# A change to a kernel

A Trainium2 kernel in Tile. Each change is traced through the code before it is run; then its result is given, and at the end why.

## The inputs

From the reference program:

~~~python
D_MODEL = 1024
BATCH = 1
SEQ = 256
DEPTH = 2
MIX_WIDTH = 2 * D_MODEL
HEAD_DIM = 128
HGRN_WIDTH = MIX_WIDTH // 2
NSA_WIDTH = MIX_WIDTH - HGRN_WIDTH
HGRN_HEADS = HGRN_WIDTH // HEAD_DIM
NSA_HEADS = NSA_WIDTH // HEAD_DIM
NSA_KV_GROUPS = 2
NSA_HEADS_PER_GROUP = NSA_HEADS // NSA_KV_GROUPS
KV_WIDTH = NSA_KV_GROUPS * HEAD_DIM
N_BRANCHES = 3
HGRN_CHUNK = 64
CMP_BLOCK = 32
CMP_STRIDE = 16
SEL_BLOCK = 64
N_SELECT = 16
WINDOW = 512
Q_BLOCK = 128
ROPE_THETA = 500000.0
ROT_DIM = HEAD_DIM // 4
NORM_EPS = 1e-6
FORCE_SCORE = 1e4
IN_SPLITS = (HGRN_WIDTH, HGRN_WIDTH, HGRN_WIDTH, HGRN_WIDTH,
             NSA_WIDTH, KV_WIDTH, KV_WIDTH, KV_WIDTH, KV_WIDTH, KV_WIDTH, KV_WIDTH,
             NSA_HEADS * N_BRANCHES, NSA_WIDTH)
IN_COLS = sum(IN_SPLITS)
kernel_name = "hgrn2_nsa_parallel_hybrid"
_drawn_inputs = setup_inputs
def setup_inputs(seed: int = 0) -> dict:
    key = jax.random.key(seed)
    k = jax.random.split(key, 16)
    def nrm(kk, shape, scale):
        return jax.random.normal(kk, shape, jnp.float32) * scale
    L, D = CMP_BLOCK, HEAD_DIM
    return {
        "x": nrm(k[0], (BATCH, SEQ, D_MODEL), 1.0),
        "pre_norm": 1.0 + nrm(k[1], (DEPTH, D_MODEL), 0.02),
        "post_norm": 1.0 + nrm(k[2], (DEPTH, D_MODEL), 0.02),
        "w_in": nrm(k[3], (DEPTH, D_MODEL, IN_COLS), D_MODEL ** -0.5),
        "hgrn_lb_logits": nrm(k[4], (DEPTH, HGRN_WIDTH), 0.5),
        "hgrn_out_norm": 1.0 + nrm(k[5], (DEPTH, HEAD_DIM), 0.02),
        "cmp_pos_k": nrm(k[6], (DEPTH, L, D), 0.1),
        "cmp_w1_k": nrm(k[7], (DEPTH, L * D, D), (L * D) ** -0.5),
        "cmp_b1_k": nrm(k[8], (DEPTH, D), 0.01),
        "cmp_w2_k": nrm(k[9], (DEPTH, D, D), D ** -0.5),
        "cmp_pos_v": nrm(k[10], (DEPTH, L, D), 0.1),
        "cmp_w1_v": nrm(k[11], (DEPTH, L * D, D), (L * D) ** -0.5),
        "cmp_b1_v": nrm(k[12], (DEPTH, D), 0.01),
        "cmp_w2_v": nrm(k[13], (DEPTH, D, D), D ** -0.5),
        "w_out": nrm(k[14], (DEPTH, MIX_WIDTH, D_MODEL), MIX_WIDTH ** -0.5),
    }
def setup_inputs(seed=0):
    import zlib
    import numpy as np
    out = dict(_drawn_inputs(seed))
    spreads = {}
    factors = {'cmp_pos_k': 8.0, 'cmp_b1_k': 64.0, 'cmp_b1_v': 8.0}
    for name, (base, spread) in spreads.items():
        noise = np.random.default_rng([zlib.crc32(name.encode()), seed]).standard_normal(out[name].shape)
        drawn = base * np.exp(spread * noise) if base else spread * noise
        out[name] = __import__('jax').numpy.asarray(drawn.astype(out[name].dtype))
    for name, factor in factors.items():
        out[name] = (out[name] * factor).astype(out[name].dtype)
    return out
~~~

## The kernel

This version passes the check below. Parts that the changes do not touch are left out, as marked.

~~~python
import heapq
import numpy as np
from contextlib import ExitStack
import concourse.bass as bass
import concourse.tile as tile
import concourse.bacc as bacc
from concourse import mybir
from concourse.bass_utils import run_bass_kernel_spmd
F32 = mybir.dt.float32
F32R = mybir.dt.float32r
U8 = mybir.dt.uint8
BF = mybir.dt.bfloat16
AF = mybir.ActivationFunctionType
OP = mybir.AluOpType
AX = mybir.AxisListType
D = 1024
T = 256
DEPTH = 2
HD = 128
NH = 8
G = 2
KT = D // 128
NT = T // 128
NCMP = 15
RH = 16
EPS = 1e-6
NEG = -1e30
C_HQ, C_HF, C_HI, C_HZ, C_NQ = 0, 1024, 2048, 3072, 4096
C_KC, C_KS, C_KW, C_NG, C_NZ = 5120, 5632, 6144, 6656, 6680
SCALE = HD ** -0.5
LEVELS = (1, 2, 4, 8, 16, 32)
CTW = 544
SAFE = 1e-35
UW = 1072
RING = 8
LAG = 6.0
CS = (0.0, 3.0)
CP = (2.0, 3.0)
L1 = (1.5, 1.5)
L2 = (2.5, 4.0)
L3 = 3.0
LQ = 4.0
LK = 8.0
LH = 10.0
PW = 7.0
PS = 48.0
def shape_tables():
    def rope(pos, scale):
        inv = np.float32(500000.0) ** (np.float32(-2.0) * np.arange(RH, dtype=np.float32) / np.float32(32))
        ang = pos.astype(np.float32)[:, None] * inv.astype(np.float32)[None, :]
        c = np.cos(ang.astype(np.float64)).astype(np.float32)
        s = np.sin(ang.astype(np.float64)).astype(np.float32)
        return np.concatenate([c, c, -s, s], axis=1) * np.float32(scale)
    t = np.arange(T)
    j = np.arange(128)
    parts = [np.eye(128, dtype=np.float32)]
    for scale in (SCALE, 1.0):
        r = rope(t, scale)
        parts.append(r[:128])
        parts.append(r[128:])
    e = 16 * np.arange(NCMP) + 31
    rc = np.zeros((128, 64), np.float32)
    rc[:NCMP] = rope(e, 1.0)
    parts.append(rc)
    for a in range(NT):
        cm = np.where(e[None, :] <= (a * 128 + j)[:, None], 0.0, NEG)
        parts.append(np.concatenate([cm, np.full((128, 1), NEG / 10)], axis=1).astype(np.float32))
    sel = np.zeros((128, 2, 30), np.float32)
    for part in range(2):
        for a in range(2):
            for g in range(G):
                for n in range(NCMP):
                    sel[34 * part + 16 * g + n + a, a, 15 * g + n] = 1.0
            sel[34 * part + 32 + a, a, :] = 1.0
    parts.append(sel.reshape(128, 60))
    f = np.concatenate(parts, axis=1).astype(np.float32)
    f = np.ascontiguousarray(np.pad(f, ((0, 0), (0, CTW - f.shape[1]))))
    causal = np.where(j[None, :] <= j[:, None], 0.0, NEG).astype(np.float32)
    block = ((j[:, None] // 64 == j[None, :] // 64) & (j[:, None] <= j[None, :])).astype(np.float32)
    f2 = np.ascontiguousarray(np.concatenate([causal, block], axis=1))
    ms = []
    for b in LEVELS:
        tt = np.concatenate([np.arange(x + b, x + 2 * b) for x in range(0, 128, 2 * b)])
        ms.append((j[:, None] // (2 * b) == tt[None, :] // (2 * b)) & (j[:, None] % (2 * b) < b))
    m = np.ascontiguousarray(np.concatenate(ms, axis=1).astype(np.float32))
    return f, f2, m
def build(ctx, tc, A, out):
    nc = tc.nc
    V, S, P = nc.vector, nc.scalar, nc.tensor
    cp = ctx.enter_context(tc.tile_pool(name="cp", bufs=1))
    wp = ctx.enter_context(tc.tile_pool(name="wp", bufs=1))
    sp = ctx.enter_context(tc.tile_pool(name="sp", bufs=2))
    pp = ctx.enter_context(tc.tile_pool(name="pp", bufs=1, space=bass.MemoryType.PSUM))
    def bank(tag, bufs):
        return pp.tile([128, 512], F32, name="ps_" + tag, tag=tag, bufs=bufs)
    def mmb():
        return bank("mm", 3)
    def sb_():
        return bank("s", 2)
    def tb():
        return bank("t", 2)
    def ob():
        return bank("o", 1)
    clock, heap, count = [0.0], [], [0]
    def later(lag, fn, ch):
        heapq.heappush(heap, (clock[0] + lag, count[0], ch, fn))
        count[0] += 1
    def tick(us):
        clock[0] += us
        while heap and heap[0][0] <= clock[0]:
            heapq.heappop(heap)[3]()
    def flush(*chs):
        while any(h[2] in chs for h in heap):
            due = min(h for h in heap if h[2] in chs)
            heap.remove(due)
            heapq.heapify(heap)
            due[3]()
    def quad(a, g, dt):
        return wp.tile([128, 4, 128], dt, name="q%d%d" % (a, g), tag="q%d%d" % (a, g), bufs=1)
    def slot(tag, dt=F32):
        return wp.tile([128, 1088 if tag in ("N0", "N1") else 1024], dt, name="s" + tag, tag=tag, bufs=1)
    def small(shape, nm, bufs=2):
        return sp.tile(shape, F32, name=nm, tag=nm, bufs=bufs)
    dp = ctx.enter_context(tc.tile_pool(name="dp", bufs=1, space=bass.MemoryType.DRAM))
    xs = dp.tile([T, D], F32, name="xs")
    def load_x(l, tiles=range(NT), parts=1):
        src = A["x"][0] if l == 0 else xs
        r = []
        n = D // parts
        for a in tiles:
            t = slot("B%d" % (2 + a))[:, :D]
            for q in range(parts):
                nc.sync.dma_start(out=t[:, q * n:(q + 1) * n], in_=src[a * 128:(a + 1) * 128, q * n:(q + 1) * n])
            r.append(t)
        return r
    def load_bc(tag, src, l):
        g = slot(tag)[:, :D]
        nc.sync.dma_start(out=g, in_=src[l:l + 1, :].to_broadcast([128, D]))
        return g
    def in_group(l, c0, n):
        w = A["w_in"][l].rearrange("(k p) n -> p k n", p=128)
        return [(w[:, 2 * u:2 * u + 2, c0:c0 + n], (2, n)) for u in range(KT // 2)]
    def in_pairs(l, c0):
        w = A["w_in"][l].rearrange("(k p) n -> p k n", p=128)
        return [(w[:, 4 * u:4 * u + 4, c0 + 256 * h:c0 + 256 * h + 256], (4, 256)) for h in range(2) for u in range(2)]
    def cmp_units(l, nm):
        w = A[nm][l].rearrange("(a r d) o -> d r a o", a=2, r=16)
        return [(w[:, 4 * u:4 * u + 4], (4, 2, 128)) for u in range(4)]
    def out_units(l):
        w = A["w_out"][l].rearrange("(k p) n -> p k n", p=128)
        return [(w[:, k, :], (D,)) for k in range(2 * KT)]
    plan = []
    for l in range(DEPTH):
        plan += in_group(l, C_NQ, 512) + in_group(l, C_NQ + 512, 512)
        plan += in_pairs(l, C_HF) + in_pairs(l, C_HF + 512)
        plan += in_pairs(l, C_KC) + in_group(l, C_KW, 536) + cmp_units(l, "cmp_w1_k")
        plan += in_group(l, C_KS, 512) + cmp_units(l, "cmp_w1_v")
        plan += in_pairs(l, C_HQ) + in_pairs(l, C_HQ + 512)
        plan += in_group(l, C_HI, 512) + in_group(l, C_HI + 512, 512)
        plan += in_group(l, C_HZ, 512) + in_group(l, C_HZ + 512, 512)
        plan += in_pairs(l, C_NZ) + in_pairs(l, C_NZ + 512)
        plan += out_units(l)
    class Ring:
        def __init__(self):
            self.made, self.taken, self.used = [], 0, 0
            self.split, self.lag = [], 0.0
        def convert(self, n):
            while len(self.split) < n:
                raw, hi, lo, shaped = self.made[len(self.split)]
                S.copy(out=hi, in_=raw)
                V.tensor_tensor(out=lo, in0=raw, in1=hi.bitcast(F32), op=OP.subtract)
                self.split.append((shaped(hi), shaped(lo)))
        def fill(self, n=RING):
            while len(self.made) < min(len(plan), self.used + n):
                src, dims = plan[len(self.made)]
                w = int(np.prod(dims))
                self.convert(len(self.made) - 2)
                raw = wp.tile([128, UW], F32, name="raw", tag="raw", bufs=3)[:, :w]
                hi = wp.tile([128, UW], F32R, name="whi", tag="whi", bufs=RING)[:, :w]
                lo = wp.tile([128, UW], F32R, name="wlo", tag="wlo", bufs=RING)[:, :w]
# ... lines 181 to 194 left out
                else:
                    self.convert(len(self.made))
        def take(self, n):
            self.convert(self.taken + n)
            r = self.split[self.taken:self.taken + n]
            assert len(r) == n
            self.taken += n
            return r
        def done(self, n):
            self.used += n
            self.fill()
    ct = cp.tile([128, CTW], F32, name="ct")
# ... lines 207 to 212 left out
    cm3 = cp.tile([128, 384], BF, name="cm3")
    posh = cp.tile([128, 128], F32R, name="posh")
    posl = cp.tile([128, 128], F32R, name="posl")
    colT = cp.tile([128, 32], F32, name="colT")
    lb = cp.tile([128, 2, NH], F32, name="lb")
    w2 = cp.tile([128, 2, 128], F32, name="w2")
    eps_t = cp.tile([128, 1], F32, name="eps_t")
    eps_w = cp.tile([128, 1], F32, name="eps_w")
    pat = cp.tile([128, 1024], U8, name="pat")
    mask64 = cp.tile([128, 128], U8, name="mask64")
    fl = cp.tile([128, DEPTH * 2], F32, name="fl")
    act3 = cp.tile([128, G, 96], F32, name="act3")
    pcs = cp.tile([128, 4, 96], F32, name="pcs")
    ATt = cp.tile([128, 2048], F32, name="ATt")
    AT = [ATt[:, 1024 * i:1024 * (i + 1)].rearrange("p (x t) -> p x t", x=8) for i in range(2)]
    kTh = cp.tile([128, G, 528], F32R, name="kTh")
    kTl = cp.tile([128, G, 528], F32R, name="kTl")
    def consts():
        nc.sync.dma_start(out=ct, in_=A["ct"])
    def consts2():
        rows = sp.tile([128, 128], F32, name="rows", tag="st", bufs=2)
        prow = sp.tile([128, 128], F32, name="prow", tag="st", bufs=2)
        m2 = sp.tile([128, 256], F32, name="m2", tag="st", bufs=2)
# ... lines 236 to 250 left out
        ps = tb()
        P.transpose(out=ps[:, 0:128], in_=prow, identity=ident)
        P.transpose(out=ps[:, 128:256], in_=rows, identity=ident)
        V.tensor_copy(out=posh, in_=ps[:, 0:128])
        V.tensor_tensor(out=posl, in0=ps[:, 0:128], in1=posh.bitcast(F32), op=OP.subtract)
        V.tensor_copy(out=colT, in_=ps[:, 128:160])
        V.tensor_copy(out=mask64, in_=m2[:, 128:256])
        V.tensor_copy(out=cm3[:, 128:256], in_=m2[:, 0:128])
# ... lines 259 to 264 left out
        V.tensor_tensor(out=m, in0=z0, in1=z1, op=OP.max)
        V.tensor_tensor(out=e[:, 0, :], in0=z0, in1=m, op=OP.subtract)
        V.tensor_tensor(out=e[:, 1, :], in0=z1, in1=m, op=OP.subtract)
        S.activation(out=e, in_=e, func=AF.Exp)
        V.tensor_tensor(out=s, in0=e[:, 0, :], in1=e[:, 1, :], op=OP.add)
        V.reciprocal(out=s, in_=s)
        V.tensor_tensor(out=e, in0=e, in1=s[:, None, :].to_broadcast([128, 2, NH]), op=OP.mult)
        V.tensor_tensor(out=s, in0=e[:, 0, :], in1=e[:, 1, :], op=OP.add)
        V.tensor_tensor(out=s, in0=s, in1=e[:, 0, :], op=OP.subtract)
        V.tensor_scalar(out=lb[:, 0, :], in0=s, scalar1=0.0, scalar2=None, op0=OP.max)
        V.tensor_scalar(out=lb[:, 1, :], in0=lb[:, 0, :], scalar1=-1.0, scalar2=1.0, op0=OP.mult, op1=OP.add)
    Hhi = cp.tile([128, NT, KT, 128], F32R, name="Hhi")
    Hlo = cp.tile([128, NT, KT, 128], F32R, name="Hlo")
    N = [None, None]
    qlo = cp.tile([128, NT, NH, 128], F32R, name="qlo")
    Qh, OT = {}, {}
    vhi = cp.tile([128, NT, 2, T], F32R, name="vhi")
    vlo = cp.tile([128, NT, 2, T], F32R, name="vlo")
    vcs = cp.tile([128, G, HD], F32R, name="vcs")
    gt = cp.tile([128, NT, NH, 3], F32, name="gt")
    def rstd_of(ss, n, width, nm):
        r = small([128, width], nm)
        S.activation(out=r, in_=ss, func=AF.Sqrt, bias=eps_t, scale=1.0 / n)
        V.reciprocal(out=r, in_=r)
        return r
    def norm_in(xa, a, gpre, tag, lag):
# ... lines 291 to 295 left out
        V.tensor_tensor(out=ss[:, 0:1], in0=ss[:, 0:1], in1=ss[:, 1:2], op=OP.add)
# ... lines 297 to 312 left out
        else:
            turn_h()
    def mm_a(ps, un, u, a, c, n):
        for i in range(2):
            k = 2 * u + i
            hh, hl = Hhi[:, a, k, :], Hlo[:, a, k, :]
            wh = un[0][:, i, c:c + n]
            P.matmul(out=ps, lhsT=hh, rhs=wh, start=k == 0, stop=False)
            P.matmul(out=ps, lhsT=hl, rhs=wh, start=False, stop=False)
        for i in range(2):
            P.matmul(out=ps, lhsT=Hhi[:, a, 2 * u + i, :], rhs=un[1][:, i, c:c + n], start=False,
                     stop=2 * u + i == KT - 1)
        tick(6 * n / 2400.0)
    def mm_b(ps, un, u, c):
        for i in range(4):
            k = 4 * u + i
            hh, hl = Hhi[:, :, k, :], Hlo[:, :, k, :]
            wh, wl = (t[:, i, c:c + 128] for t in un)
            P.matmul(out=ps, lhsT=wh, rhs=hh, start=k == 0, stop=False)
            P.matmul(out=ps, lhsT=wh, rhs=hl, start=False, stop=False)
            P.matmul(out=ps, lhsT=wl, rhs=hh, start=False, stop=k == KT - 1)
            if i % 2:
                tick(6 * 256 / 2400.0)
    def rope(dst, src, tab, n, scale, rows=128):
        t = small([128, n, 32], "rt%d" % n)[:rows]
        S.activation(out=dst[:, :, 32:], in_=src[:, :, 32:], func=AF.Copy, scale=scale)
        c = tab[:rows, None, 0:32].to_broadcast([rows, n, 32])
        s0 = tab[:rows, None, 32:48].to_broadcast([rows, n, 16])
        s1 = tab[:rows, None, 48:64].to_broadcast([rows, n, 16])
        V.tensor_tensor(out=t, in0=src[:, :, 0:32], in1=c, op=OP.mult)
        V.tensor_tensor(out=dst[:, :, 0:16], in0=src[:, :, 16:32], in1=s0, op=OP.mult)
        V.tensor_tensor(out=dst[:, :, 16:32], in0=src[:, :, 0:16], in1=s1, op=OP.mult)
        V.tensor_tensor(out=dst[:, :, 0:32], in0=dst[:, :, 0:32], in1=t, op=OP.add)
    def a_pair(ring, evac, lag):
        units, ps = [], {}
        for n in range(8 + lag):
            for a, i in ((0, n), (1, n - lag)):
                if not 0 <= i < 8:
                    continue
                if a == 0:
                    units += ring.take(1)
                g, u = divmod(i, 4)
                if u == 0:
                    ps[a, g] = mmb()
                mm_a(ps[a, g], units[i], u, a, 0, 512)
                if a:
                    ring.done(1)
                if u == 3:
                    evac(a, g, ps[a, g])
    def b_group(ring, evac):
        for hp in range(2):
            un = ring.take(2)
            ps = mmb()
            for i in range(2):
                for u in range(2):
                    mm_b(ps[:, i * 256:(i + 1) * 256], un[u], u, i * 128)
                    if i:
                        ring.done(1)
            evac(hp, ps)
    def nq_evac(a, g, ps):
        st = sp.tile([128, 4, 128], F32, name="st", tag="st", bufs=2)
# ... lines 374 to 402 left out
    def nsplit():
        for a in range(NT):
            for g in range(2):
                zv = OT[a, g]
                hi, lo = Hhi[:, a, 4 * g:4 * g + 4, :], Hlo[:, a, 4 * g:4 * g + 4, :]
                S.copy(out=hi, in_=zv)
                V.tensor_tensor(out=lo, in0=zv, in1=hi.bitcast(F32), op=OP.subtract)
    def kcvc(l, ring):
        kcs = []
        def evac(i, ps):
            KC = slot("N%d" % i, F32R).rearrange("p (r c) -> p r c", c=68)
            src = ps.rearrange("p (g m r) -> p g m r", g=2, r=16)
            hi = KC[:, :, 0:32].rearrange("p r (g m) -> p g m r", g=2)
            lo = KC[:, :, 34:66].rearrange("p r (g m) -> p g m r", g=2)
            for g in range(G):
                S.copy(out=hi[:, g], in_=src[:, g])
                V.tensor_tensor(out=lo[:, g], in0=src[:, g], in1=hi[:, g].bitcast(F32), op=OP.subtract)
            for c0, p_ in ((32, posh), (66, posl)):
                pv = p_[:, (2 * i + l) * 32:(2 * i + l + 1) * 32].rearrange("p (a r) -> p r a", a=2)
                V.tensor_copy(out=KC[:, :, c0:c0 + 2], in_=pv.bitcast(F32))
            kcs.append(KC)
        b_group(ring, evac)
        return kcs
    def compress(l, i, ring, KC):
        un = ring.take(4)
        yp = sb_()
        for r in range(16):
            wh, wl = (t[:, r % 4].rearrange("p a o -> p (a o)") for t in un[r // 4])
            P.matmul(out=yp[0:68, 0:256], lhsT=KC[:, r, :], rhs=wh, start=r == 0, stop=False)
            P.matmul(out=yp[0:68, 0:256], lhsT=KC[:, r, :], rhs=wl, start=False, stop=r == 15)
            if r % 4 == 3:
                ring.done(1)
            tick(2 * 256 / 2400.0)
        ys = small([128, 256], "st")
        act = small([128, 30], "ca")
        S.copy(out=ys[0:68], in_=yp[0:68, 0:256])
        def sums():
            y1 = tb()
            for a in range(2):
                P.matmul(out=y1[:, 0:30], lhsT=ys[0:68, a * 128:(a + 1) * 128], rhs=sel[0:68, a, :],
                         start=a == 0, stop=a == 1)
            S.activation(out=act, in_=y1[:, 0:30], func=AF.Silu, bias=colT[:, 2 * i + l:2 * i + l + 1])
            if i:
                S.activation(out=eps_w, in_=act[:, 0:1], func=AF.Exp, scale=0.0)
                a3 = act3.rearrange("p g (c n) -> p g c n", c=3)
                S.copy(out=a3[:, :, :, 0:NCMP], in_=act.rearrange("p (g n) -> p g n", g=2)[:, :, None, :]
                       .to_broadcast([128, 2, 3, NCMP]))
            later(L2[i], second, "c")
        def second():
            y2 = tb()
            n = 96 if i else NCMP
            for g in range(G):
                lhs = act3[:, g, :] if i else act[:, g * 15:(g + 1) * 15]
                P.matmul(out=y2[0:n, g * 128:(g + 1) * 128], lhsT=lhs, rhs=w2[:, i, :], start=True, stop=True)
            y2v = y2[0:n, 0:256].rearrange("p (g d) -> p g d", g=2)
            if i:
                S.copy(out=vcs[0:96], in_=y2v)
                V.tensor_tensor(out=vcs[32:64], in0=y2v[32:64], in1=vcs[32:64].bitcast(F32), op=OP.subtract)
                return
            kst = sp.tile([128, 2, 128], F32, name="kst", tag="st", bufs=2)
            rope(kst[0:NCMP], y2v, rope_c, 2, 1.0, NCMP)
            def third():
                tp = tb()
                for g in range(G):
                    P.transpose(out=tp[:, g * 128:g * 128 + NCMP], in_=kst[0:NCMP, g, :],
                                identity=ident[0:NCMP, 0:NCMP])
                split_k(256, NCMP, tp.rearrange("p (g n) -> p g n", g=4)[:, 0:2, 0:NCMP])
            later(L3, third, "c")
        later(L1[i], sums, "c")
    def split_k(o, n, src):
        S.copy(out=kTh[:, :, o:o + n], in_=src)
        V.tensor_tensor(out=kTl[:, :, o:o + n], in0=src, in1=kTh[:, :, o:o + n].bitcast(F32), op=OP.subtract)
    KOFF = ((128, 0), (272, 400))
    def keys(a, br, ps):
        kst = sp.tile([128, 2, 128], F32, name="kst", tag="st", bufs=2)
        rope(kst, ps.rearrange("p (g d) -> p g d", g=2), rope_k[a], 2, 1.0)
        def turn_k():
            tp = tb()
            for g in range(G):
                P.transpose(out=tp[:, g * 128:(g + 1) * 128], in_=kst[:, g, :], identity=ident)
            o = KOFF[br][a]
            split_k(o, 128, tp[:, 0:256].rearrange("p (g t) -> p g t", g=2))
        later(LK, turn_k, "k")
    def vals(a, br, ps):
        hi, lo = vhi[:, a, br, :], vlo[:, a, br, :]
        S.copy(out=hi, in_=ps)
        V.tensor_tensor(out=lo, in0=ps, in1=hi.bitcast(F32), op=OP.subtract)
    def kv_s(ring):
        un = ring.take(4)
        for a in range(NT):
            ps = mmb()
            for u in range(4):
                mm_a(ps, un[u], u, a, 0, 512)
                if a:
                    ring.done(1)
            keys(a, 0, ps[:, 0:256])
            vals(a, 0, ps[:, 256:512])
    def kv_w(ring):
        un = ring.take(4)
        for a in range(NT):
            ps = mmb()
            for u in range(4):
                mm_a(ps[:, 0:256], un[u], u, a, 0, 256)
            keys(a, 1, ps[:, 0:256])
            ps = sb_()
            for u in range(4):
                mm_a(ps[:, 0:280], un[u], u, a, 256, 280)
                if a:
                    ring.done(1)
            vals(a, 1, ps[:, 0:256])
            S.activation(out=gt[:, a].rearrange("p h b -> p (h b)"), in_=ps[:, 256:280], func=AF.Sigmoid)
    def attend(a, g):
        nk = a + 1
        per = 4 // nk
        pc = small([128, 4, 16], "pc")
        nm = small([128, 4, 2], "nm")
        sm = small([128, 4, 3], "sm")
        Pm, PTs = [], {}
        box = {}
        def scores(i):
            if i % per == 0:
                tag = (("N2",), ("N3", "B4"), ("B2",), ("B3", "B4"))[2 * g + a][i // per]
                box["P"] = slot(tag).rearrange("p (i b t) -> p i b t", i=per, b=2)
            Pm.append(box["P"][:, i % per])
            ps = sb_()
            qh, ql = Qh[a, g][:, i, :], qlo[:, a, 4 * g + i, :]
            def qk(out, k0, k1):
                P.matmul(out=out, lhsT=qh, rhs=kTh[:, g, k0:k1], start=True, stop=False)
                P.matmul(out=out, lhsT=qh, rhs=kTl[:, g, k0:k1], start=False, stop=False)
                P.matmul(out=out, lhsT=ql, rhs=kTh[:, g, k0:k1], start=False, stop=True)
            if a == 0:
                qk(ps[:, 0:272], 128, 400)
                sb = [ps[:, 0:128], ps[:, 144:272]]
                mk = [cm3[:, 128:256]] * 2
                cm = ps[:, 128:144]
            else:
                flush("k")
                qk(ps[:, 0:272], 0, 272)
                p2 = sb_()
                qk(p2[:, 0:256], 272, 528)
                sb = [ps[:, 0:256], p2[:, 0:256]]
                mk = [cm3[:, 128:384], cm3[:, 0:256]]
                cm = ps[:, 256:272]
            V.tensor_tensor(out=pc[:, i, :], in0=cm, in1=cmask[a], op=OP.add)
            for b in range(2):
                V.tensor_tensor_reduce(out=sb[b], in0=sb[b], in1=mk[b], scale=-1.0, scalar=3e38, op0=OP.add,
                                       op1=OP.min, accum_out=nm[:, i, b:b + 1])
            for b in range(2):
                S.activation(out=Pm[i][:, b, :], in_=sb[b], func=AF.Exp, bias=nm[:, i, b:b + 1], scale=-1.0,
                             accum_out=sm[:, i, 1 + b:2 + b])
        def cmp_exp():
            m = small([128, 4], "cm")
            V.tensor_reduce(out=m, in_=pc, axis=AX.X, op=OP.max)
            V.tensor_tensor(out=pc, in0=pc, in1=m[:, :, None].to_broadcast([128, 4, 16]), op=OP.subtract)
            S.activation(out=pc, in_=pc, func=AF.Exp)
        def coefs():
            V.tensor_reduce(out=sm[:, :, 0], in_=pc, axis=AX.X, op=OP.add)
# ... lines 560 to 571 left out
        def turn_c():
            box["pcT"] = sp.tile([128, 512], F32R, name="pcT", tag="st", bufs=2)
            tp = tb()
            for h in range(4):
                P.transpose(out=tp[0:96, h * 128:(h + 1) * 128], in_=pcs[:, h, :], identity=ident)
            S.copy(out=box["pcT"][0:96], in_=tp[0:96])
        def turn_p(turn, hp, k):
            PT = slot("%s%d" % ("NB"[g], turn % 2), F32R)[:, 0:1024].rearrange("p (x y) -> p x y", x=2)
# ... lines 580 to 589 left out
        def values(hp, k):
# ... lines 591 to 594 left out
            PT = PTs.pop((hp, k))
# ... lines 596 to 598 left out
            for b in range(2):
# ... lines 600 to 602 left out
                P.matmul(out=oh, lhsT=vh, rhs=pl, start=False, stop=False)
                P.matmul(out=oh, lhsT=vl, rhs=ph, start=False, stop=(k == nk - 1 and b == 1))
            if (hp, k) == (1, nk - 1):
                OT[a, g] = quad(a, g, F32)
                S.copy(out=OT[a, g], in_=box["o"].rearrange("p (h t) -> p h t", h=4))
        soft = [lambda i=i: scores(i) for i in range(4)] + [cmp_exp, coefs]
        steps = [(hp, k) for hp in range(2) for k in range(nk)]
        late = [lambda: turn_p(0, *steps[0]), turn_c]
        for n, st in enumerate(steps):
            if n + 1 < len(steps):
                late.append(lambda m=n + 1: turn_p(m, *steps[m]))
            late.append(lambda m=n: values(*steps[m]))
        return soft, late
    def attention(wait, span):
        order = [(0, 0), (1, 0), (0, 1), (1, 1)]
        seq = []
        prev = []
        for a, g in order + [(None, None)]:
            soft, late = attend(a, g) if a is not None else ([], [])
            ch = "a%d" % g if g is not None else None
            n = max(len(soft), len(prev))
            for i in range(n):
                if i < len(soft):
                    seq.append((1.0 if prev else 1.6, ch, soft[i]))
                if i < len(prev):
                    seq.append((1.0,) + prev[i])
            prev = [(ch, f) for f in late]
        step = span / sum(w for w, ch, f in seq)
        for w, ch, f in seq:
            later(wait, f, ch)
            wait += w * step
    HT = (("A0", "A1", "A2", "A3"), ("B0", "B1", "B2", "B3"))
    def hgrn_fk(l, c, ring, F, K, scaled):
        def evac(hp, ps):
            s = slice(hp * 512, hp * 512 + 512)
            S.activation(out=F[:, s], in_=ps, func=AF.Sigmoid)
            S.activation(out=K[:, s], in_=ps, func=AF.Sigmoid, scale=-1.0)
            if l > 0:
                for i in range(2):
                    h = 4 * c + 2 * hp + i
                    s1 = slice(hp * 512 + i * 256, hp * 512 + (i + 1) * 256)
                    S.activation(out=F[:, s1], in_=F[:, s1], func=AF.Identity, scale=lb[:, 1, h:h + 1],
                                 bias=lb[:, 0, h:h + 1])
                    if scaled:
                        V.tensor_scalar(out=K[:, s1], in0=K[:, s1], scalar1=lb[:, 1, h:h + 1], scalar2=None,
                                        op0=OP.mult)
        b_group(ring, evac)
    def hgrn_fast(l, c, ring):
        F, C, K, Q = (slot(t)[:, 0:1024] for t in HT[c])
        hgrn_fk(l, c, ring, F, K, False)
        fs = small([128, 8, 2, 2], "fs")
        ce = small([128, 8, 2, 2], "ce")
        base = small([128, 8, 2, 2], "base")
        km = small([128, 8, 2, 2], "km")
        rg = small([128, 8, 2], "rg64")
        gc = small([128, 2, 8, 2], "gc")
        rc = small([128, 2, 8, 2], "rc")
        low = small([128, 2, 8], "low")
        ok = small([128, 8], "ok")
        p64 = small([128, 8, 2], "p64")
        mx = small([128, 4, 2, 2], "mx")
        kx = small([128, 4, 2], "kx")
        Fb = F.rearrange("p (b t) -> p b t", t=32)
        Cb = C.rearrange("p (b t) -> p b t", t=32)
        b4 = base.rearrange("p (h a) x y -> p h a x y", a=2)
        c4 = ce.rearrange("p (h a) x y -> p h a x y", a=2)
        p4 = p64.rearrange("p (h a) x -> p h a x", a=2)
        Qh = Q.rearrange("p (n y t) -> p n y t", y=2, t=32)
        kf = km.rearrange("p u x y -> p (u x y)")
        rf = rg.rearrange("p u x -> p (u x)")
        k64, kxt = F[:, 0:512], F[:, 512:1024]
        K1 = slot("N%d" % (2 + c))
        nc.gpsimd.memset(K1, 0.0)
        def forward():
            V.tensor_copy(out=fs.rearrange("p u x y -> p (u x y)"), in_=Fb[:, :, 0])
            V.memset(Fb[:, :, 0:1], 0.0)
            V.tensor_tensor_scan(out=C, data0=F, data1=pat, initial=0.0, op0=OP.mult, op1=OP.add)
        def ends():
            V.tensor_copy(out=ce.rearrange("p u x y -> p (u x y)"), in_=Cb[:, :, 31])
            V.tensor_copy(out=km[:, :, :, 0], in_=fs[:, :, :, 1])
            V.tensor_tensor(out=gc[:, 0], in0=ce[:, :, :, 0], in1=fs[:, :, :, 1], op=OP.mult)
            V.tensor_copy(out=gc[:, 1], in_=ce[:, :, :, 1])
            V.tensor_tensor(out=low, in0=gc[:, :, :, 0], in1=gc[:, :, :, 1], op=OP.min)
            V.tensor_tensor(out=ok, in0=low[:, 0], in1=low[:, 1], op=OP.mult)
            V.tensor_reduce(out=fl[:, 2 * l + c:2 * l + c + 1], in_=ok, axis=AX.X, op=OP.min)
            V.tensor_scalar(out=ok, in0=ok, scalar1=SAFE, scalar2=None, op0=OP.is_ge)
            V.tensor_scalar(out=rc, in0=gc, scalar1=SAFE, scalar2=None, op0=OP.max)
            V.reciprocal(out=rc, in_=rc)
            okb = ok[:, :, None].to_broadcast([128, 8, 2])
            V.tensor_tensor(out=km[:, :, :, 1], in0=rc[:, 1], in1=okb, op=OP.mult)
            V.tensor_tensor(out=rg, in0=rc[:, 0], in1=okb, op=OP.mult)
            if l > 0:
                kh = kf.rearrange("p (h n) -> p h n", h=4)
                V.tensor_tensor(out=kh, in0=kh, in1=lb[:, 1, 4 * c:4 * c + 4, None].to_broadcast([128, 4, 8]),
                                op=OP.mult)
            V.tensor_copy(out=K1.rearrange("p (b t) -> p b t", t=32)[:, 1:, 0], in_=kf[:, 0:31])
            V.tensor_copy(out=Q[:, 1023:1024], in_=kf[:, 31:32])
        def backward():
            V.tensor_tensor_scan(out=Q[:, 0:1023][:, ::-1], data0=F[:, 1:1024][:, ::-1],
                                 data1=K1[:, 1:1024][:, ::-1], initial=kf[:, 31:32], op0=OP.mult, op1=OP.add)
        def scale():
            V.tensor_tensor(out=K, in0=K, in1=Q, op=OP.mult)
        def refs():
            V.tensor_copy(out=base[:, :, :, 0], in_=fs[:, :, :, 0])
            V.tensor_tensor(out=base[:, :, :, 1], in0=fs[:, :, :, 0], in1=gc[:, 0], op=OP.mult)
            V.tensor_tensor(out=p64, in0=base[:, :, :, 1], in1=ce[:, :, :, 1], op=OP.mult)
            V.tensor_copy(out=mx[:, :, 0, :], in_=b4[:, :, 1, 0, :])
            V.tensor_tensor(out=mx[:, :, 1, :], in0=b4[:, :, 1, 1, :],
                            in1=p4[:, :, 1, 0:1].to_broadcast([128, 4, 2]), op=OP.mult)
            V.tensor_tensor(out=kx[:, :, 0], in0=c4[:, :, 0, 0, 1], in1=p4[:, :, 0, 1], op=OP.mult)
            V.tensor_copy(out=kx[:, :, 1], in_=c4[:, :, 0, 1, 1])
        def lower_keys():
            K4 = K.rearrange("p (h a x t) -> p h a x t", h=4, a=2, x=2)
            V.tensor_tensor(out=k64.rearrange("p (u t) -> p u t", u=8),
                            in0=K.rearrange("p (u x t) -> p u x t", u=8, x=2)[:, :, 0, :],
                            in1=ce[:, :, 0, 1:2].to_broadcast([128, 8, 64]), op=OP.mult)
            V.tensor_tensor(out=kxt.rearrange("p (h x t) -> p h x t", h=4, x=2), in0=K4[:, :, 0],
                            in1=kx[:, :, :, None].to_broadcast([128, 4, 2, 64]), op=OP.mult)
        for i, f in enumerate((forward, ends, backward, scale, refs, lower_keys)):
            later(CS[c] + CP[c] * i, f, "p%d" % c)
        def rest():
            flush("p%d" % c)
            def q_evac(hp, ps):
                s = slice(hp * 512, hp * 512 + 512)
                V.tensor_tensor(out=Q[:, s], in0=ps, in1=C[:, s], op=OP.mult)
            b_group(ring, q_evac)
            q64, qx = C[:, 0:512], C[:, 512:1024]
            Q5 = Q.rearrange("p (h a x y t) -> p h a x y t", h=4, a=2, x=2, y=2)
            V.tensor_tensor(out=q64.rearrange("p (u y t) -> p u y t", u=8, y=2),
                            in0=Q.rearrange("p (u x y t) -> p u x y t", u=8, x=2, y=2)[:, :, 1],
                            in1=base[:, :, 1, :, None].to_broadcast([128, 8, 2, 32]), op=OP.mult)
            V.tensor_tensor(out=qx.rearrange("p (h b t) -> p h b t", h=4, b=4),
                            in0=Q5[:, :, 1].rearrange("p h x y t -> p h (x y) t"),
                            in1=mx.rearrange("p h x y -> p h (x y)")[:, :, :, None].to_broadcast([128, 4, 4, 32]),
                            op=OP.mult)
            V.tensor_tensor(out=Qh[:, :, 0, :], in0=Qh[:, :, 0, :], in1=rf[:, :, None].to_broadcast([128, 16, 32]),
                            op=OP.mult)
            def block(hp):
                ps = sb_()
                for i in range(4):
                    b = 4 * hp + i
                    P.matmul(out=ps[:, i * 128:(i + 1) * 128], lhsT=K[:, b * 128:(b + 1) * 128],
                             rhs=Q[:, b * 128:(b + 1) * 128], start=True, stop=True)
                V.copy_predicated(out=AT[c][:, 4 * hp:4 * hp + 4, :],
                                  mask=mask64[:, None, :].to_broadcast([128, 4, 128]),
                                  data=ps.rearrange("p (i t) -> p i t", i=4))
            def level64():
                ps = sb_()
                for b in range(8):
                    P.matmul(out=ps[0:64, b * 64:(b + 1) * 64], lhsT=k64[:, b * 64:(b + 1) * 64],
                             rhs=q64[:, b * 64:(b + 1) * 64], start=True, stop=True)
                S.copy(out=AT[c][0:64, :, 64:128], in_=ps[0:64].rearrange("p (u t) -> p u t", u=8))
            for i, f in enumerate((lambda: block(0), lambda: block(1), level64, lambda: cross(kxt, qx, 128, c))):
                later(LH + 1.5 * i, f, "h%d" % c)
        return rest
    AXs = [None]
    def cross(kt, qt, st, c):
        ps = sb_()
        for i in range(4):
            P.matmul(out=ps[:, i * 128:(i + 1) * 128], lhsT=kt[:, i * st:i * st + 128],
# ... lines 763 to 765 left out
        S.copy(out=AXs[0][:, c * 512:(c + 1) * 512], in_=ps)
# ... lines 767 to 769 left out
        def rest():
            def q_evac(hp, ps):
                s = slice(hp * 512, hp * 512 + 512)
                S.copy(out=qd[:, s], in_=ps)
                V.tensor_tensor(out=QP[:, s], in0=ps, in1=Pf[:, s], op=OP.mult)
            b_group(ring, q_evac)
            for hp in range(2):
                ps = sb_()
                for i in range(4):
                    b = 4 * hp + i
                    P.matmul(out=ps[:, i * 128:(i + 1) * 128], lhsT=KS[:, b * 128:(b + 1) * 128],
                             rhs=qd[:, b * 128:(b + 1) * 128], start=True, stop=True)
                V.tensor_tensor(out=AT[c][:, 4 * hp:4 * hp + 4, :], in0=ps.rearrange("p (i t) -> p i t", i=4),
                                in1=ident[:, None, :].to_broadcast([128, 4, 128]), op=OP.mult)
            for li, B in enumerate(LEVELS + (64,)):
                ps = sb_()
                nb = 64 // B
                qv = QP.rearrange("p (x two b) -> p x two b", two=2, b=B)
                kv_ = KS.rearrange("p (x two b) -> p x two b", two=2, b=B)
                pv = Pf.rearrange("p (x two b) -> p x two b", two=2, b=B)[:, :, :, 0:1]
                ms = 64 if B == 64 else 128
                for b in range(8):
                    P.matmul(out=ps[0:ms, b * 64:(b + 1) * 64].rearrange("p (x b) -> p x b", b=B),
                             lhsT=KS[:, b * 128:b * 128 + ms], rhs=qv[:, b * nb:(b + 1) * nb, 1, :],
                             start=True, stop=True)
                av = AT[c].rearrange("p x (n two b) -> p x n two b", two=2, b=B)[:, :, :, 1, :]
                pv4 = ps.rearrange("p (x n b) -> p x n b", x=8, b=B)
                if B == 64:
                    V.tensor_copy(out=av[0:64], in_=pv4[0:64])
                else:
                    mk = lm[:, li * 64:(li + 1) * 64].rearrange("p (n b) -> p n b", b=B)
                    V.copy_predicated(out=av, mask=mk[:, None].to_broadcast([128, 8, nb, B]), data=pv4)
                n = 1024 // (2 * B)
                V.tensor_tensor(out=qv[:, :, 1, :], in0=qv[:, :, 1, :], in1=pv[:, :, 0, :].to_broadcast([128, n, B]),
                                op=OP.mult)
                V.tensor_tensor(out=kv_[:, :, 0, :], in0=kv_[:, :, 0, :], in1=pv[:, :, 1, :].to_broadcast([128, n, B]),
                                op=OP.mult)
                if B < 64:
                    V.tensor_tensor(out=pv[:, :, 0, :], in0=pv[:, :, 0, :], in1=pv[:, :, 1, :], op=OP.mult)
            cross(KS, QP[:, 128:], 256, c)
# ... lines 810 to 828 left out
        def norm():
            r = small([128, NT, 8], "hr")
            S.activation(out=r, in_=ss, func=AF.Sqrt, bias=eps_t, scale=1.0 / HD)
            V.reciprocal(out=r, in_=r)
            rs[0] = r
# ... lines 834 to 841 left out
        def evac(a, g, ps):
            S.copy(out=vi[a][:, g * 512:(g + 1) * 512], in_=ps)
        a_pair(ring, evac, 3)
        return vi
    def hz(l, ring, rs):
        held = {}
        def evac(a, c, ps):
# ... lines 849 to 856 left out
            for c in range(2):
                og = sp.tile([128, 4, 128], F32, name="og", tag="st", bufs=2)
# ... lines 859 to 872 left out
        a_pair(ring, evac, 8)
    def mm_o(parts, hi, lo, un, first, last):
        for ps, s in parts:
            wh, wl = un[0][:, s], un[1][:, s]
# ... lines 877 to 884 left out
        for i, (ps, s) in enumerate(parts):
# ... lines 886 to 890 left out
        for ps, s in parts:
# ... lines 892 to 909 left out
        un = ring.take(8)
# ... lines 911 to 918 left out
    def layers(general):
        ring = Ring()
# ... lines 921 to 944 left out
        ring.fill()
        ring.lag = LAG
        if not general:
            consts2()
        for l in range(DEPTH):
            a_pair(ring, nq_evac, 8 if l else 4)
            rests = []
            for c in range(2):
                if general:
                    rests.append(hgrn_general(l, c, ring, lm))
                else:
                    if l and c == 0:
                        nc.gpsimd.memset(ATt, 0.0)
                    rests.append(hgrn_fast(l, c, ring))
            for i, nm in enumerate(("cmp_w2_k", "cmp_w2_v")):
                nc.sync.dma_start(out=w2[:, i, :], in_=A[nm][l])
            kcs = kcvc(l, ring)
            kv_w(ring)
            compress(l, 0, ring, kcs[0])
            kv_s(ring)
            compress(l, 1, ring, kcs[1])
            flush("q")
            attention(PW, PS)
            for c in range(2):
                rests[c]()
            vi = hi(ring)
            rs = hgrn_o(l, vi)
            hz(l, ring, rs)
            nz(ring)
            flush("a0", "a1", "o", "u")
            if l == DEPTH - 1 and not general:
                decide()
            nsplit()
            out_proj(l, ring)
            flush("n")
    fi = cp.tile([1, 1], mybir.dt.int32, name="fi")
    def decide():
        fm = small([128, 1], "fm", 1)
        f1 = small([1, 1], "f1", 1)
        V.tensor_reduce(out=fm, in_=fl, axis=AX.X, op=OP.min)
        ps = tb()
        P.transpose(out=ps[0:1, 0:128], in_=fm, identity=ident)
        V.tensor_reduce(out=f1, in_=ps[0:1, 0:128], axis=AX.X, op=OP.min)
        V.tensor_scalar(out=fi, in0=f1, scalar1=SAFE, scalar2=None, op0=OP.is_lt)
# ... lines 989 to 993 left out
_INS = ["x", "pre_norm", "post_norm", "w_in", "hgrn_lb_logits", "hgrn_out_norm", "cmp_pos_k", "cmp_w1_k", "cmp_b1_k",
        "cmp_w2_k", "cmp_pos_v", "cmp_w1_v", "cmp_b1_v", "cmp_w2_v", "w_out"]
def kernel(**inputs):
# ... lines 997 to 999 left out
    A = {n: nc.dram_tensor("in_" + n, a.shape, mybir.dt.from_np(a.dtype), kind="ExternalInput").ap()
         for n, a in arrays.items()}
    out = nc.dram_tensor("out_x", (1, T, D), F32, kind="ExternalOutput").ap()
# ... lines 1003 to 1007 left out
~~~

## The check

Each version is built for the chip and then run in the instruction-level simulator with its race detector on. The run must end, and the outputs must be finite and agree with the reference within bounds. A version can fail by a data race, a semaphore race, a deadlock, NaN or inf, wrong values, a read of memory that it has not written, or a refusal by the build. The simulator fills memory that was never written with NaN and refuses most reads of bytes that still belong to an earlier tile. Tile gives a tile its slot at its first write; tiles of one tag take their slots in the order in which the code first writes them, while other ready work may be reordered; a deadlock over slots is found when the kernel is built.

## Change 1, to the kernel above

~~~diff
--- before.py
+++ after.py
@@ -33,17 +33,18 @@
 SAFE = 1e-35
 UW = 1072
 RING = 8
-LAG = 6.0
+W1 = 1.6
+LAG = 4.0
 CS = (0.0, 3.0)
 CP = (2.0, 3.0)
 L1 = (1.5, 1.5)
 L2 = (2.5, 4.0)
 L3 = 3.0
-LQ = 4.0
-LK = 8.0
-LH = 10.0
+LQ = 5.0
+LK = 5.0
+LH = 12.0
 PW = 7.0
-PS = 48.0
+PS = 44.0
 def shape_tables():
     def rope(pos, scale):
         inv = np.float32(500000.0) ** (np.float32(-2.0) * np.arange(RH, dtype=np.float32) / np.float32(32))
@@ -149,12 +150,15 @@
     def out_units(l):
         w = A["w_out"][l].rearrange("(k p) n -> p k n", p=128)
         return [(w[:, k, :], (D,)) for k in range(2 * KT)]
+    def weave(a, b):
+        return [u for pair in zip(a, b) for u in pair]
     plan = []
     for l in range(DEPTH):
         plan += in_group(l, C_NQ, 512) + in_group(l, C_NQ + 512, 512)
         plan += in_pairs(l, C_HF) + in_pairs(l, C_HF + 512)
-        plan += in_pairs(l, C_KC) + in_group(l, C_KW, 536) + cmp_units(l, "cmp_w1_k")
-        plan += in_group(l, C_KS, 512) + cmp_units(l, "cmp_w1_v")
+        plan += in_pairs(l, C_KC)
+        plan += weave(in_group(l, C_KW, 536), cmp_units(l, "cmp_w1_k"))
+        plan += weave(in_group(l, C_KS, 512), cmp_units(l, "cmp_w1_v"))
         plan += in_pairs(l, C_HQ) + in_pairs(l, C_HQ + 512)
         plan += in_group(l, C_HI, 512) + in_group(l, C_HI + 512, 512)
         plan += in_group(l, C_HZ, 512) + in_group(l, C_HZ + 512, 512)
@@ -423,16 +427,21 @@
             kcs.append(KC)
         b_group(ring, evac)
         return kcs
-    def compress(l, i, ring, KC):
-        un = ring.take(4)
-        yp = sb_()
-        for r in range(16):
-            wh, wl = (t[:, r % 4].rearrange("p a o -> p (a o)") for t in un[r // 4])
-            P.matmul(out=yp[0:68, 0:256], lhsT=KC[:, r, :], rhs=wh, start=r == 0, stop=False)
-            P.matmul(out=yp[0:68, 0:256], lhsT=KC[:, r, :], rhs=wl, start=False, stop=r == 15)
-            if r % 4 == 3:
-                ring.done(1)
-            tick(2 * 256 / 2400.0)
+    def compress(l, i, ring, KC, step, done):
+        yp = ob()
+        for u in range(4):
+            step(u, ring.take(1)[0])
+            ring.done(1)
+            un = ring.take(1)[0]
+            for r in range(4):
+                wh, wl = (t[:, r].rearrange("p a o -> p (a o)") for t in un)
+                first, last = u == r == 0, u == r == 3
+                P.matmul(out=yp[0:68, 0:256], lhsT=KC[:, 4 * u + r, :], rhs=wh, start=first, stop=False)
+                P.matmul(out=yp[0:68, 0:256], lhsT=KC[:, 4 * u + r, :], rhs=wl, start=False, stop=last)
+                tick(2 * 256 / 2400.0)
+            ring.done(1)
+            if u == 3:
+                done()
         ys = small([128, 256], "st")
         act = small([128, 30], "ca")
         S.copy(out=ys[0:68], in_=yp[0:68, 0:256])
@@ -487,30 +496,31 @@
         hi, lo = vhi[:, a, br, :], vlo[:, a, br, :]
         S.copy(out=hi, in_=ps)
         V.tensor_tensor(out=lo, in0=ps, in1=hi.bitcast(F32), op=OP.subtract)
-    def kv_s(ring):
-        un = ring.take(4)
-        for a in range(NT):
-            ps = mmb()
-            for u in range(4):
-                mm_a(ps, un[u], u, a, 0, 512)
-                if a:
-                    ring.done(1)
-            keys(a, 0, ps[:, 0:256])
-            vals(a, 0, ps[:, 256:512])
-    def kv_w(ring):
-        un = ring.take(4)
-        for a in range(NT):
-            ps = mmb()
-            for u in range(4):
-                mm_a(ps[:, 0:256], un[u], u, a, 0, 256)
-            keys(a, 1, ps[:, 0:256])
-            ps = sb_()
-            for u in range(4):
-                mm_a(ps[:, 0:280], un[u], u, a, 256, 280)
-                if a:
-                    ring.done(1)
-            vals(a, 1, ps[:, 0:256])
-            S.activation(out=gt[:, a].rearrange("p h b -> p (h b)"), in_=ps[:, 256:280], func=AF.Sigmoid)
+    def kv_s(l, ring, KC):
+        ps = [mmb(), mmb()]
+        def step(u, un):
+            for a in range(NT):
+                mm_a(ps[a], un, u, a, 0, 512)
+        def done():
+            for a in range(NT):
+                keys(a, 0, ps[a][:, 0:256])
+            for a in range(NT):
+                vals(a, 0, ps[a][:, 256:512])
+        compress(l, 1, ring, KC, step, done)
+    def kv_w(l, ring, KC):
+        ps = [mmb(), mmb()]
+        p2 = [sb_(), sb_()]
+        def step(u, un):
+            for a in range(NT):
+                mm_a(ps[a][:, 0:256], un, u, a, 0, 256)
+                mm_a(p2[a][:, 0:280], un, u, a, 256, 280)
+        def done():
+            for a in range(NT):
+                keys(a, 1, ps[a][:, 0:256])
+            for a in range(NT):
+                vals(a, 1, p2[a][:, 0:256])
+                S.activation(out=gt[:, a].rearrange("p h b -> p (h b)"), in_=p2[a][:, 256:280], func=AF.Sigmoid)
+        compress(l, 0, ring, KC, step, done)
     def attend(a, g):
         nk = a + 1
         per = 4 // nk
@@ -520,6 +530,7 @@
         Pm, PTs = [], {}
         box = {}
         def scores(i):
+            flush("k")
             if i % per == 0:
                 tag = (("N2",), ("N3", "B4"), ("B2",), ("B3", "B4"))[2 * g + a][i // per]
                 box["P"] = slot(tag).rearrange("p (i b t) -> p i b t", i=per, b=2)
@@ -536,7 +547,6 @@
                 mk = [cm3[:, 128:256]] * 2
                 cm = ps[:, 128:144]
             else:
-                flush("k")
                 qk(ps[:, 0:272], 0, 272)
                 p2 = sb_()
                 qk(p2[:, 0:256], 272, 528)
@@ -623,7 +633,7 @@
             n = max(len(soft), len(prev))
             for i in range(n):
                 if i < len(soft):
-                    seq.append((1.0 if prev else 1.6, ch, soft[i]))
+                    seq.append((1.0 if prev else W1, ch, soft[i]))
                 if i < len(prev):
                     seq.append((1.0,) + prev[i])
             prev = [(ch, f) for f in late]
@@ -652,7 +662,7 @@
         hgrn_fk(l, c, ring, F, K, False)
         fs = small([128, 8, 2, 2], "fs")
         ce = small([128, 8, 2, 2], "ce")
-        base = small([128, 8, 2, 2], "base")
+        base = small([128, 8, 2], "base")
         km = small([128, 8, 2, 2], "km")
         rg = small([128, 8, 2], "rg64")
         gc = small([128, 2, 8, 2], "gc")
@@ -660,14 +670,13 @@
         low = small([128, 2, 8], "low")
         ok = small([128, 8], "ok")
         p64 = small([128, 8, 2], "p64")
-        mx = small([128, 4, 2, 2], "mx")
+        mx = small([128, 4, 2], "mx")
         kx = small([128, 4, 2], "kx")
         Fb = F.rearrange("p (b t) -> p b t", t=32)
         Cb = C.rearrange("p (b t) -> p b t", t=32)
-        b4 = base.rearrange("p (h a) x y -> p h a x y", a=2)
+        b4 = base.rearrange("p (h a) x -> p h a x", a=2)
         c4 = ce.rearrange("p (h a) x y -> p h a x y", a=2)
         p4 = p64.rearrange("p (h a) x -> p h a x", a=2)
-        Qh = Q.rearrange("p (n y t) -> p n y t", y=2, t=32)
         kf = km.rearrange("p u x y -> p (u x y)")
         rf = rg.rearrange("p u x -> p (u x)")
         k64, kxt = F[:, 0:512], F[:, 512:1024]
@@ -703,12 +712,10 @@
         def scale():
             V.tensor_tensor(out=K, in0=K, in1=Q, op=OP.mult)
         def refs():
-            V.tensor_copy(out=base[:, :, :, 0], in_=fs[:, :, :, 0])
-            V.tensor_tensor(out=base[:, :, :, 1], in0=fs[:, :, :, 0], in1=gc[:, 0], op=OP.mult)
-            V.tensor_tensor(out=p64, in0=base[:, :, :, 1], in1=ce[:, :, :, 1], op=OP.mult)
-            V.tensor_copy(out=mx[:, :, 0, :], in_=b4[:, :, 1, 0, :])
-            V.tensor_tensor(out=mx[:, :, 1, :], in0=b4[:, :, 1, 1, :],
-                            in1=p4[:, :, 1, 0:1].to_broadcast([128, 4, 2]), op=OP.mult)
+            V.tensor_tensor(out=base, in0=fs[:, :, :, 0], in1=gc[:, 0], op=OP.mult)
+            V.tensor_tensor(out=p64, in0=base, in1=ce[:, :, :, 1], op=OP.mult)
+            V.tensor_copy(out=mx[:, :, 0], in_=b4[:, :, 1, 0])
+            V.tensor_tensor(out=mx[:, :, 1], in0=b4[:, :, 1, 1], in1=p4[:, :, 1, 0], op=OP.mult)
             V.tensor_tensor(out=kx[:, :, 0], in0=c4[:, :, 0, 0, 1], in1=p4[:, :, 0, 1], op=OP.mult)
             V.tensor_copy(out=kx[:, :, 1], in_=c4[:, :, 0, 1, 1])
         def lower_keys():
@@ -718,7 +725,10 @@
                             in1=ce[:, :, 0, 1:2].to_broadcast([128, 8, 64]), op=OP.mult)
             V.tensor_tensor(out=kxt.rearrange("p (h x t) -> p h x t", h=4, x=2), in0=K4[:, :, 0],
                             in1=kx[:, :, :, None].to_broadcast([128, 4, 2, 64]), op=OP.mult)
-        for i, f in enumerate((forward, ends, backward, scale, refs, lower_keys)):
+        def scale_c():
+            Ch = C.rearrange("p (n y t) -> p n y t", y=2, t=32)[:, :, 0, :]
+            V.tensor_tensor(out=Ch, in0=Ch, in1=rf[:, :, None].to_broadcast([128, 16, 32]), op=OP.mult)
+        for i, f in enumerate((forward, ends, backward, scale, refs, lower_keys, scale_c)):
             later(CS[c] + CP[c] * i, f, "p%d" % c)
         def rest():
             flush("p%d" % c)
@@ -727,16 +737,12 @@
                 V.tensor_tensor(out=Q[:, s], in0=ps, in1=C[:, s], op=OP.mult)
             b_group(ring, q_evac)
             q64, qx = C[:, 0:512], C[:, 512:1024]
-            Q5 = Q.rearrange("p (h a x y t) -> p h a x y t", h=4, a=2, x=2, y=2)
-            V.tensor_tensor(out=q64.rearrange("p (u y t) -> p u y t", u=8, y=2),
-                            in0=Q.rearrange("p (u x y t) -> p u x y t", u=8, x=2, y=2)[:, :, 1],
-                            in1=base[:, :, 1, :, None].to_broadcast([128, 8, 2, 32]), op=OP.mult)
-            V.tensor_tensor(out=qx.rearrange("p (h b t) -> p h b t", h=4, b=4),
-                            in0=Q5[:, :, 1].rearrange("p h x y t -> p h (x y) t"),
-                            in1=mx.rearrange("p h x y -> p h (x y)")[:, :, :, None].to_broadcast([128, 4, 4, 32]),
-                            op=OP.mult)
-            V.tensor_tensor(out=Qh[:, :, 0, :], in0=Qh[:, :, 0, :], in1=rf[:, :, None].to_broadcast([128, 16, 32]),
-                            op=OP.mult)
+            Q5 = Q.rearrange("p (h a x t) -> p h a x t", h=4, a=2, x=2)
+            V.tensor_tensor(out=q64.rearrange("p (u t) -> p u t", u=8),
+                            in0=Q.rearrange("p (u x t) -> p u x t", u=8, x=2)[:, :, 1],
+                            in1=base[:, :, 1, None].to_broadcast([128, 8, 64]), op=OP.mult)
+            V.tensor_tensor(out=qx.rearrange("p (h x t) -> p h x t", h=4, x=2), in0=Q5[:, :, 1],
+                            in1=mx[:, :, :, None].to_broadcast([128, 4, 2, 64]), op=OP.mult)
             def block(hp):
                 ps = sb_()
                 for i in range(4):
@@ -959,10 +965,8 @@
             for i, nm in enumerate(("cmp_w2_k", "cmp_w2_v")):
                 nc.sync.dma_start(out=w2[:, i, :], in_=A[nm][l])
             kcs = kcvc(l, ring)
-            kv_w(ring)
-            compress(l, 0, ring, kcs[0])
-            kv_s(ring)
-            compress(l, 1, ring, kcs[1])
+            kv_w(l, ring, kcs[0])
+            kv_s(l, ring, kcs[1])
             flush("q")
             attention(PW, PS)
             for c in range(2):
~~~

### Trace

1. The diff, in order.
 - Constants: `W1`, `LAG` 6→4, `LQ` 4→5, `LK` 8→5, `LH` 10→12, `PS` 48→44. They move the clock times at which closures are traced.
 - `weave`, `plan`: the unit order for KW/cmp_k and KS/cmp_v (tags `raw`, `whi`, `wlo`).
 - `compress`: takes `step`, `done`; `yp` moves from tag `s` to tag `o`; units are taken singly.
 - `kv_s`, `kv_w`: both row tiles accumulate together in two `mm` banks, and two `s` banks for `kv_w`; `keys` for both tiles run in `done`.
 - `scores`: `flush("k")` for every `a`.
 - `attention`: 1.6 becomes `W1`, the same value.
 - `hgrn_fast`: `base` is [128,8,2], `mx` is [128,4,2]; `scale_c` multiplies the `y=0` half of `C`; `q64`, `qx` lose their `y` split.
 - `layers`: new call forms.

2. Does the woven plan match the takes? The plan is KW0, c0, KW1, c1, KW2, c2, KW3, c3. `step(u, ring.take(1)[0])` takes KWu and the second `ring.take(1)[0]` takes cu. For u=0, r runs 0..3 with `KC[:, 4 * u + r, :]` = 0..3; for u=2 it is 8..11; for u=3 it is 12..15. `cmp_units` cuts `4*u:4*u+4` on r, so the rows agree. Each `done(1)` follows the last traced read of its unit: 8 takes and 8 dones per call.

3. Do the open accumulation groups collide? `kv_w` holds `ps[0]`, `ps[1]` of three `mm` banks, `p2[0]`, `p2[1]` of two `s` banks and `yp` in the one `o` bank: five different banks. The Trainium skill's PSUM page makes `first_mm` clear a whole bank on the quadrants written, so separate banks keep the groups apart. For each group start falls at k=0 and stop at `2 * u + i == KT - 1`, that is u=3, i=1. For `yp`, `u == r == 0` and `u == r == 3` both come out right. No fault in the sums.

4. Is the HGRN algebra kept? The old `q64` used `fs` for y=0 and `fs*gc0` for y=1, before Q's y=0 half was scaled by `rg`. The new Q holds that `rg` already through `C`, and `base` is `fs*gc0` for both halves. Where `ok` holds, `rg = 1/gc0`, so y=0 gives `fs` again. `mx` follows the same way: `b4[:, :, 1, 0]`, and `b4[:, :, 1, 1]` times `p4[:, :, 1, 0]`, each [128,4]. Where `ok` is 0 the general path is what `fl` exists for, though its use is partly left out. `scale_c` comes after `ends` has copied `Cb[:, :, 31]`, and `flush("p%d" % c)` puts it before `q_evac` reads `C`. `rf` has 16 columns, matching n=16 blocks of 64. The operands are VectorE on SBUF, which is legal.

5. Which `sp` tiles of tag `st` are live at the end of `kv_w`? `done()` calls `keys(0,1,..)` and `keys(1,1,..)`, each making `kst = sp.tile(..., tag="st", bufs=2)` and writing it in `rope`. Their readers are the transposes in `turn_k`, registered by `later(LK, turn_k, "k")`. Directly after `done()`, `ys = small([128, 256], "st")` takes the same tag, with bufs=2, and `S.copy(out=ys[0:68], ...)` writes it. That makes three tiles in two slots: kst0, kst1, ys. So ys needs kst0 to be released, which needs the transposes of turn_k for a=0.

6. Is that alone a deadlock? Not alone: the transposes need only kst0, `ident` and a `t` bank, and other ready work may overtake the blocked copy. The question is what orders their bank. Let the clock be c at `done()`; no tick lies between `done()` and `later(L1[i], sums, "c")`. `turn_k` twice is due at c+5.0 and `sums` at c+1.5.

7. Which closure is traced first? `kv_s` then ticks 6*512/2400 = 1.28 per `mm_a`: c+1.28 pops none of the three, and c+2.56 pops `sums`. Both `turn_k` are still in the heap; their time comes after c+5.0. No `flush("k")` lies between, as it stands only in `scores`, after `kv_s`. So `y1 = tb()` with its matmul is written in code before `tp = tb()` of either `turn_k`.

8. Now the chain. Both are tag `t`, and tiles of one tag are first written in code order, so tp's first write follows y1's. y1's first write is `lhsT=ys[0:68, ...]`, which needs ys. ys needs a `st` slot, thus kst0 released. kst0 is released only after `P.transpose(out=tp..., in_=kst[:, g, :])`, whose first write of tp stands behind y1. The circle is closed: y1 → ys → kst0's release → tp → y1. A free second `t` bank does not help, as the order and not the count holds tp back.

9. Would the earlier code show the same circle, making this count suspect? There kst0 of `kv_w` is followed by 4 ticks of 0.64 (a=1 keys), 8 of 0.70 around it and 16 of 0.213 before `ys`. Counting only what follows `keys(0)`: 2.8 + 2.56 + 2.8 + 3.4 = 11.6, past LK=8, so its `turn_k` is traced before ys. In `kv_s` it is 4*1.28 + 3.4 = 8.5, again past 8. There kst0 was free of anything behind ys; the new `done` drops all that clock time between.

10. Remaining places. `kv_s` repeats the pattern with kst0, kst1, ys and `sums` at +1.5 against +5.0. The added `flush("k")` in `scores` comes at least `PW`=7 later and cannot reorder the earlier trace. The `o` bank is released by the copy to `ys`, so it is held up by the same circle. Bodies such as `turn_q` and `fill` are left out and add nothing to break it.

11. Weighing: weights, banks and HGRN algebra hold. The slot cycle between tags `st` and `t` follows from printed times and holds on every schedule that keeps tag order, already in layer 0's `kv_w`. The build is expected to find the cycle before any value is computed.

Verdict before the run: it deadlocks (chance of passing: 7 in 100).

### Result

The version deadlocked.

~~~text
DeadlockException: Deadlock detected!
Tile st_1141 (needed by I-1143, InstTensorCopy from kernel.py::447) is waiting for a slot of tag 'st' (without tag= or offset=, a tile's tag is its name) of pool 'sp' (bufs=2); all of that tag's slots are held by kst_1121, kst_1128.
Tile ps_o_1146 (needed by I-1169, InstMatmult from kernel.py::439) is waiting for a slot of tag 'o' of pool 'pp' (bufs=1); all of that tag's slots are held by ps_o_932.
Tile whi_1582 (needed by I-1691, InstTensorCopy from kernel.py::174) is waiting for a slot of tag 'whi' (without tag= or offset=, a tile's tag is its name) of pool 'wp' (bufs=8); all of that tag's slots are held by whi_1024, whi_1071, whi_1117, whi_1385, whi_1413, whi_1481, whi_1508, whi_973.
Tile raw_1746 (needed by I-1749, InstDMACopy from kernel.py::195) is waiting for a slot of tag 'raw' (without tag= or offset=, a tile's tag is its name) of pool 'wp' (bufs=3); all of that tag's slots are held by raw_1581, raw_1613, raw_1707.
Tile ps_mm_1897 (needed by I-1898, InstMatmult from kernel.py::324) is waiting for a slot of tag 'mm' of pool 'pp' (bufs=3); all of that tag's slots are held by ps_mm_1144, ps_mm_1145, ps_mm_1812.
Tile sA0_1810 (needed by I-1896, InstTensorCopy from kernel.py::849) is waiting for a slot of tag 'A0' of pool 'wp' (bufs=1); all of that tag's slots are held by sA0_442.
If the tiles on a line above must be live at the same time, raise bufs= for their tag or give some of them another tag.
  line 1007, in kernel: with tile.TileContext(nc) as tc, ExitStack() as ctx:
~~~

## Trying a fix

Steps 5 to 8 found it: st_1141 is `ys`, waiting on kst_1121 and kst_1128; ps_o_932, awaited by ps_o_1146, is `yp`, read by `ys`. The repair tried traces both `turn_k` before `y1` takes its `t` turn; `flush("k")` in `sums` serves both calls without more memory.

~~~diff
--- before.py
+++ after.py
@@ -447,4 +447,5 @@
         S.copy(out=ys[0:68], in_=yp[0:68, 0:256])
         def sums():
+            flush("k")
             y1 = tb()
             for a in range(2):
~~~

Both `tp` tiles now precede `y1` in tag `t`, and their transposes need only `kst`, so `ys` gets a slot and frees the `o` bank. In `kv_s`, `third` is traced near c+9.4, before `done` near c+13.65, so its `kst` is free too. No tile or byte is added. The nested `flush` edits the heap in place, as `scores` already does. The remaining risk is a later fault hidden in left-out lines or the woven ring. Chance of passing: 84 in 100.

The patched version passed the check.

The pass confirms the `st`/`t` cycle; the patched version was not run on a chip. It cures the fault: tracing order is what changes. Not "both `turn_k`": the first before `y1` suffices, since `ys` needs one slot; the earlier kernel's second `turn_k`, 2.8 + 3.4 = 6.2 after its `keys` against `LK` = 8, was still pending. The lag `LK` = 5.0 is cut short. An `LK` below `L1` was another place. The call in `kv_s` was not tested alone.

## Why change 1 failed

The deciding rule is the check's own: a tile takes its slot at its first write, and tiles of one tag are first written in code order. A release that stands behind a later tile in a second tag therefore cannot come first, however many banks are free. Before the change, the clock time between `keys(0)` and `ys` outlasted `LK`, so the first `turn_k` was traced ahead of `ys`.

On a chip. The build stops while the instructions are being ordered, so no program exists and nothing reaches a chip.

The trace in hindsight. Step 8 decided it, with the clock times of step 7, which hold on recounting.

The first result confirms the `st` wait of steps 5 and 6 and the held `o` bank of step 10. Its message does not print the `t` order of step 8; the pass bears that out, as the patch changes only when `turn_k` is traced. Step 10's remark that `kv_s` repeats the pattern holds on paper, since the message names only the `ys` of `kv_w`; the patched `sums` serves both calls. Steps 3 and 4 fit the pass, which keeps those lines.

To carry over. When a change batches producers of a rotating tag and removes clock time between them, list the tiles that share the tag and trace which deferred closure is written first. If every release that could give a tile its slot stands, through a second tag's write order, behind a write that needs that tile, the cycle is closed even with a free bank there.
